# A change to a kernel

A Trainium2 kernel in raw Bass. Each change is traced through the code before it is run; then its result is given, and at the end why.

## The inputs

From the reference program:

~~~python
D_MODEL = 1024
BATCH = 1
SEQ = 512
DEPTH = 2
GLA_HEADS = 4
GLA_DK = D_MODEL // 2 // GLA_HEADS
GLA_DV = D_MODEL // GLA_HEADS
GLA_GATE_RANK = 16
GLA_TAU = 16.0
GLA_CHUNK = 64
SWA_HEADS = 16
SWA_KV_HEADS = 2
SWA_HD = 64
WINDOW = 128
SWA_BLOCK = 128
N_BUCKETS = 32
MAX_DISTANCE = 128
PEER_HEADS = 8
PEER_NKEYS = 128
PEER_NEXPERTS = PEER_NKEYS * PEER_NKEYS
PEER_QDIM = 256
PEER_TOPK = 16
PEER_TOKEN_BLOCK = 128
EPS = 1e-6
GLA_QK_W = GLA_HEADS * GLA_DK
GLA_V_W = GLA_HEADS * GLA_DV
SWA_Q_W = SWA_HEADS * SWA_HD
SWA_KV_W = SWA_KV_HEADS * SWA_HD
SPLIT_SIZES = (GLA_QK_W, GLA_QK_W, GLA_V_W, GLA_GATE_RANK, GLA_V_W, SWA_Q_W, SWA_KV_W, SWA_KV_W, D_MODEL, D_MODEL)
IN_W = GLA_QK_W * 2 + GLA_V_W * 2 + GLA_GATE_RANK + SWA_Q_W + SWA_KV_W * 2 + D_MODEL * 2
kernel_name = 'hybrid_gla_swa_peer_block'
_drawn_inputs = setup_inputs
def setup_inputs(seed: int = 0) -> dict:
    key = jax.random.key(seed)
    ks = jax.random.split(key, 21)
    f32 = jnp.float32
    nrm = lambda k, shape, s: jax.random.normal(k, shape, f32) * s
    L, D = DEPTH, D_MODEL
    return {
        'x': nrm(ks[0], (BATCH, SEQ, D), 1.0),
        'c': nrm(ks[1], (BATCH, D), 1.0),
        'w_ada': nrm(ks[2], (L, D, 6 * D), 0.5 * D ** -0.5),
        'b_ada': nrm(ks[3], (L, 6 * D), 0.02),
        'norm1_g': 1.0 + nrm(ks[4], (L, D), 0.02),
        'w_in': nrm(ks[5], (L, D, IN_W), D ** -0.5),
        'gla_gate_w2': nrm(ks[6], (L, GLA_GATE_RANK, GLA_QK_W), GLA_GATE_RANK ** -0.5),
        'gla_gate_b': nrm(ks[7], (L, GLA_QK_W), 0.1),
        'gla_norm_g': 1.0 + nrm(ks[8], (L, GLA_DV), 0.02),
        'swa_qnorm_g': 1.0 + nrm(ks[9], (L, SWA_HD), 0.02),
        'swa_knorm_g': 1.0 + nrm(ks[10], (L, SWA_HD), 0.02),
        'swa_sinks': nrm(ks[11], (L, SWA_HEADS), 0.5),
        'rel_bias': nrm(ks[12], (N_BUCKETS, SWA_HEADS), 0.2),
        'w_up_a': nrm(ks[13], (L, GLA_V_W, D), GLA_V_W ** -0.5),
        'w_up_b': nrm(ks[14], (L, SWA_Q_W, D), SWA_Q_W ** -0.5),
        'w_out': nrm(ks[15], (L, D, D), D ** -0.5),
        'norm2_g': 1.0 + nrm(ks[16], (L, D), 0.02),
        'peer_wq': nrm(ks[17], (L, D, PEER_HEADS * PEER_QDIM), D ** -0.5),
        'peer_subkeys': nrm(ks[18], (L, 2, PEER_NKEYS, PEER_QDIM // 2), (PEER_QDIM // 2) ** -0.5),
        'peer_u': nrm(ks[19], (L, PEER_NEXPERTS, D), D ** -0.5),
        'peer_v': nrm(ks[20], (L, PEER_NEXPERTS, D), 1.0),
    }
def setup_inputs(seed=0):
    import zlib
    import numpy as np
    out = dict(_drawn_inputs(seed))
    spreads = {}
    factors = {'gla_norm_g': 3.495, 'swa_qnorm_g': 7.51, 'swa_knorm_g': 6.515, 'swa_sinks': 53.692}
    for name, (base, spread) in spreads.items():
        noise = np.random.default_rng([zlib.crc32(name.encode()), seed]).standard_normal(out[name].shape)
        drawn = base * np.exp(spread * noise) if base else spread * noise
        out[name] = __import__('jax').numpy.asarray(drawn.astype(out[name].dtype))
    for name, factor in factors.items():
        out[name] = (out[name] * factor).astype(out[name].dtype)
    return out
~~~

## The kernel

This version passes the check below. Parts that the changes do not touch are left out, as marked.

~~~python
from contextlib import ExitStack
import numpy as np
import concourse.bass as bass
from concourse import mybir
ALU = mybir.AluOpType
ACT = mybir.ActivationFunctionType
F32 = mybir.dt.float32
F32R = mybir.dt.float32r
U32 = mybir.dt.uint32
AX_X = mybir.AxisListType.X
P = 128
DEPTH, SEQ, D = 2, 512, 1024
TT = SEQ // P
KC = D // P
# ... lines 15 to 20 left out
PH, NK, TOPK = 8, 128, 16
PICKS = PH * TOPK
DT = TT - 1
DSEQ = DT * P
VB = 6
RING = 8
SPLITS = 4
ROW0 = 9
FIRST_PAIRS = 6
EARLY_BANDS = 10
BAND_BANKS = (0, 1, 4, 5, 6, 7)
ROOTS = (8, 9, 0, 1, 2, 3, 4, 5, 6, 7)
ROOT_BANKS = (4, 5, 6, 7, 2, 3, 6, 7, 2, 3)
LOW0 = 28
# ... lines 35 to 40 stand in the diff
U_VE = U_U + NK
N_SPLIT = U_VE + NK
N_ADA1 = 2 * KC
N_ADA2 = N_ADA - N_ADA1
RAW = 4
FILL = [None if _i % 4 == 0 else U_MIXA + 3 + _i - _i // 4 for _i in range(SH)]
PER_ITEM = 12 * 3 * KC // SH
SWAPPED = {U_OUT - 3: U_OUT - 2, U_OUT - 2: U_OUT - 3}
def held(m):
    return SWAPPED[m] if m in SWAPPED else m
def streamed_at(m):
    return N_ADA2 * (m - 2) // (U_SQ - 2), N_ADA2 * (m - 1) // (U_SQ - 2)
ORDER_OF = []
for _l in range(DEPTH):
# ... lines 55 to 63 left out
    ORDER_OF.append(_o + [("w", m) for m in range(U_WQ + 2, N_SPLIT)])
START = [sum(len(o) for o in ORDER_OF[:_l]) for _l in range(DEPTH + 1)]
PLACE = [{u: START[_l] + p for p, u in enumerate(ORDER_OF[_l])} for _l in range(DEPTH)]
SLOT = [{u: p - NK * _l for u, p in PLACE[_l].items()} for _l in range(DEPTH)]
COPIES_M = 32
def copies_by(l, p):
    first, last = PLACE[l]["w", U_SQ] - START[l], PLACE[l]["w", U_MIXB] - START[l]
    return COPIES_M * min(max(p - first + 1, 0), last - first) // (last - first)
COLUMN_UNITS = ([(m, "act") for m in range(U_Q, U_V)] + [(m, "act") for m in range(U_SQ, U_MIXA)]
                + [(m, "act" if held(m) % 2 == 0 else "dve") for m in range(U_MIXA, U_OUT)]
                + [(m, "dve") for m in range(U_WQ, U_U)] + [(m, "act") for m in range(U_U, U_VE)])
ORDER = {m: n for n, (m, _) in enumerate(COLUMN_UNITS)}
DONE = {}
for _m, _e in COLUMN_UNITS:
    DONE[_m] = (_e, sum(1 for k, e in COLUMN_UNITS if e == _e and k <= _m))
ACT_DONE = sum(1 for _, e in COLUMN_UNITS if e == "act")
DVE_DONE = sum(1 for _, e in COLUMN_UNITS if e == "dve")
C_IDENT, C_IOTA, C_SCAN, C_CAUSAL, C_HEADS, C_ONES, N_CONST = 0, 128, 256, 768, 896, 1024, 1152
# ... lines 82 to 111 left out
def clears_by(l, p):
    first, last = PLACE[l]["w", U_SQ] - START[l], PLACE[l]["w", U_U - 8] - START[l]
    return CLEARS * min(max(p - first + 1, 0), last - first) // (last - first)
# ... lines 115 to 131 left out
def trunk(nc, stream, x_in, c_in, cols_in, rows_in, w2_in, sub_in, rel_in, onehot_in, mask_in, const_in,
          out):
    band_d = nc.dram_tensor("band_bias", (SH, P * 384), F32, kind="Internal").ap()
    act_d = nc.dram_tensor("expert_act", (NK * P * SEQ, 1), F32, kind="Internal").ap()
    act_units = act_d.rearrange("(i j t) o -> i j (t o)", i=NK, j=P)
# ... lines 137 to 141 left out
    def at(name, kb, shape, dt=F32):
        return nc.alloc_sbuf_tensor_at(name, shape, dt, offset=base + int(kb * 1024))
    x = at("x", 0, [P, TT, D])
    raw = at("raw", 16, [P, RAW, 1024])
    w_hi = at("w_hi", 32, [P, 2, 1024], F32R)
    w_lo = at("w_lo", 40, [P, 2, 1024], F32R)
    h_hi = at("h_hi", 48, [P, KC, SEQ], F32R)
    h_lo = at("h_lo", 64, [P, KC, SEQ], F32R)
# ... lines 150 to 156 left out
    Z = 95
# ... lines 158 to 206 left out
    cand = at("cand", Z + 64, [P, TT, 256])
    best = at("best", Z + 68, [P, TT, PH, TOPK])
    posi = at("posi", Z + 70, [P, TT, PH, TOPK], U32)
    half_i = at("half_i", Z + 72, [P, PICKS], U32)
    half_f = at("half_f", Z + 72.5, [P, PICKS])
    picked = at("picked", Z + 73, [P, 2, PICKS])
    gden = at("gden", Z + 74.5, [P, 16])
    match = at("match", Z + 76, [P, PH * TOPK, TOPK])
    pair_s = at("pair_s", Z + 84, [P, TT, 2, P])
    pair_t = at("pair_t", Z + 88, [P, TT, 2, TOPK])
    pair_i = at("pair_i", Z + 88.5, [P, TT, 2, TOPK], U32)
# ... lines 218 to 223 stand in the diff
    acts0 = at("acts0", Z + 25.5, [P, PICKS])
    gate_r = at("gate_r", Z + 26, [P, DT, PH, TOPK])
    gate_v = at("gate_v", Z + 28, [P, DT, PH, TOPK])
    gate_i = at("gate_i", Z + 29.5, [P, DT, PH, TOPK], U32)
    same = at("same", Z + 84, [P, DT * TOPK * (PICKS - TOPK)])
    gate_f = at("gate_f", Z + 106, [P, DT, PH, TOPK])
    zeros = at("zeros", Z + 100, [P, 512])
    g_hi = at("g_hi", Z + 0, [P, 2, 8, DSEQ], F32R)
    raw_more = at("raw_more", 48, [P, RING - RAW, 1024])
    w_hi_more = at("w_hi_more", 64, [P, SPLITS - 2, 1024], F32R)
    w_lo_more = at("w_lo_more", 72, [P, SPLITS - 2, 1024], F32R)
# ... lines 235 to 248 left out
    with ExitStack() as ctx:
        ps = ctx.enter_context(nc.psum_tensor("ps", [P, 8, 512], F32))
        def sem(name):
            return ctx.enter_context(nc.semaphore(name))
        raw_loaded = [sem(f"raw_loaded{b}") for b in range(RAW)]
        ada_used, hi_ready, lo_ready, unit_used = sem("ada_used"), sem("hi_ready"), sem("lo_ready"), sem("unit_used")
        c_loaded, ada_first_loaded = sem("c_loaded"), [sem(f"ada_first_loaded{b}") for b in range(KC)]
        band_loaded, mod_ready = sem("band_loaded"), sem("mod_ready")
        col_act, col_dve, row_done = sem("col_act"), sem("col_dve"), sem("row_done")
# ... lines 258 to 285 left out
        gel_stored = [sem("gel_stored0"), sem("gel_stored1")]
        ag_loaded, w_prod, w_hi_ready, w_ready = ([sem(f"ag_loaded{b}") for b in range(4)], sem("w_prod"),
                                                  sem("w_hi_ready"), sem("w_ready"))
        out_ready, out_stored, down_lo = sem("out_ready"), sem("out_stored"), sem("down_lo")
        tile_done, row_tile = sem("tile_done"), sem("row_tile")
        x_half, half_sq, xn_act = sem("x_half"), sem("half_sq"), sem("xn_act")
        down_stored, row_added = sem("down_stored"), sem("row_added")
        acts_got = [sem(f"acts_got{g}") for g in range(PH)]
        down_loaded = [sem(f"down_loaded{u}") for u in range(RING)]
        down_got = [sem(f"down_got{b}") for b in range(VB)]
        act_step, dve_step, fence = sem("act_step"), sem("dve_step"), sem("fence")
        w2_loaded = sem("w2_loaded")
        block = ctx.enter_context(nc.Block())
        def used(l, m):
# ... lines 300 to 305 stand in the diff
            return w_hi[:, n % SPLITS, :] if n % SPLITS < 2 else w_hi_more[:, n % SPLITS - 2, :]
        def down_low(n):
            return w_lo[:, n % SPLITS, :] if n % SPLITS < 2 else w_lo_more[:, n % SPLITS - 2, :]
        def logits_of(i):
            return logit[:, i % 3] if i % 3 < 2 else logit_2[:]
        def state_at(c, h):
            return state[:, c % 3, h, :] if c % 3 < 2 else state_2[:, h, :]
        def band_at(h):
            return band_a[:, h, :] if h < 10 else band_b[:, h - 10, :] if h < 15 else band_c[:, 0, :]
        def late_bands(c):
            return range(2 * c, 2 * c + 2) if 2 * c >= EARLY_BANDS else ()
# ... lines 317 to 319 left out
        def _(sp):
            def load(place, b):
                sp.dma_start(raw[:, b, :], stream[bass.ds(place, 1)].rearrange("o p f -> p (o f)")
                             ).then_inc(raw_loaded[b], 16)
            def load_split(l, m, b):
                sp.wait_ge(lo_ready, m + (l * U_VE - RAW + 1))
                load(m + (PLACE[l]["w", 0 + U_U] - U_U + N_ADA1), b)
            def load_down(l, n):
                if n < RAW:
                    sp.wait_ge(lo_ready, (l + 1) * U_VE - RAW + n + 1)
                elif n < RING:
                    sp.wait_ge(unit_used, used(l, U_VE - 1))
# ... lines 332 to 344 left out
            def load_listed(l, first, last):
                for p in range(first, last):
                    slot = SLOT[l][ORDER_OF[l][p]]
                    if p < RAW and l:
                        sp.wait_ge(down_lo, l * NK - RING + p + 1)
                    elif p >= RAW:
                        kind, k = ORDER_OF[l][p - RAW]
                        if kind == "w":
                            sp.wait_ge(lo_ready, l * U_VE + held(k) + 1)
                        else:
                            sp.wait_ge(ada_used, ada_count(l, k))
                    load(N_ADA1 + START[l] + p, slot % RAW)
# ... lines 357 to 381 left out
            for l in range(DEPTH):
                load_listed(l, 0 if l else 2, RAW)
                if l == 0:
                    bands = band_d.rearrange("h (p c) -> p h c", p=P)
                    load_listed(0, RAW, RAW + 2)
# ... lines 387 to 395 left out
                load_listed(l, RAW if l else RAW + 2, 2 * RAW)
# ... lines 397 to 400 left out
                load_listed(l, 2 * RAW, swa)
# ... lines 402 to 411 left out
                load_listed(l, swa, swa + RAW)
                at_item = swa + RAW
# ... lines 414 to 420 left out
                queries = PLACE[l]["w", U_WQ + RAW] - START[l]
# ... lines 422 to 424 left out
                load_listed(l, queries, queries + RAW)
                for m in range(U_WQ + 2 * RAW, U_U + 124):
                    load_split(l, m, m % RAW)
                    if 0 <= m - U_U < NK - COPIES_M:
                        copy_down(l, COPIES_M + m - U_U)
                def load_pair(pair, b):
                    src = bass.ds(pair * 2, 2)
                    sp.dma_start(a_in[:, b], act_units[src, :, P:SEQ].rearrange("i j t -> j i t")
# ... lines 433 to 437 left out
                load_split(l, U_U + 124, 0)
                for tt in range(DT):
                    sp.wait_ge(gate_put[tt], (l + 1) * PICKS * 16)
                for s in range(2):
                    sp.wait_ge(gel_stored[s], 16 * (l * (NK // 2) + 12) + 16)
                for b in range(4):
                    load_pair(b, b)
                for n in range(125, NK):
                    load_split(l, U_U + n, n % RAW)
                for n in range(RAW):
# ... lines 448 to 450 left out
                for n in range(RAW, RING):
                    load_down(l, n)
                for s in range(2):
                    sp.wait_ge(gel_stored[s], 16 + (l + 1) * (NK // 2) * 16)
# ... lines 455 to 465 left out
        def _(act):
            step = Chain(act, act_step)
            def copy(o, i):
                return act.activation(o, i, ACT.Copy)
            def split_at(l, m, r, s, b):
                act.wait_ge(raw_loaded[b], (r + 1) * 16)
                act.wait_ge(unit_used, used(l, m) - 2)
                copy(w_hi[:, s, :], raw[:, b, :]).then_inc(hi_ready, 1)
            def split_next(l, m):
                slot = SLOT[l]["w", held(m)]
                split_at(l, m, slot // RAW, m % 2, slot % RAW)
            def split_early(l, m):
                slot = SLOT[l]["w", m]
                act.wait_ge(raw_loaded[slot % RAW], (slot // RAW + 1) * 16)
                copy(w_hi[:, m, :], raw[:, slot % RAW, :]).then_inc(hi_ready, 1)
            def load_sqrt():
                act.activation(spare[:], const[:, C_ONES:C_ONES + 1], ACT.Sqrt)
            def split_down(l, n):
                act.wait_ge(down_loaded[n % RING], 16 * (l * (NK // RING) + n // RING + 1))
                act.wait_ge(unit_used, used(l, U_VE + n - SPLITS if n >= SPLITS else U_VE - 2 + min(n, 1)))
                copy(down_hi(n), down_raw(n)).then_inc(hi_ready, 1)
            def column_out(l, m, dst, func=ACT.Copy):
                act.activation(dst, ps[0:dst.shape[0], ORDER[m] % 2, :], func).then_inc(col_act, 1)
# ... lines 489 to 493 left out
            def rows_out(l, m):
# ... lines 495 to 498 left out
                for tt in range(TT):
                    if tt < TT - 1:
                        act.wait_ge(row_tile, (l * 4 + g) * (TT - 1) + tt + 1)
                    else:
                        act.wait_ge(unit_used, used(l, m))
                    act.activation(dst[:, tt, w], ps[:, 4 + tt, :], ACT.Copy if m < U_R else ACT.Silu).then_inc(row_done, 1)
            def after_unit(l, m):
                if m in (U_V + 3, U_V + 7, U_R + 3, U_R + 7):
                    rows_out(l, m)
                act.wait_ge(unit_used, used(l, m))
# ... lines 509 to 511 left out
                elif m < U_LR:
                    column_out(l, m, k_g[:, m - U_K, :])
                elif m == U_LR:
                    column_out(l, m, lrT[:])
                elif m in range(U_SQ, U_SV):
                    square(l, m)
                    column_out(l, m, qT_s[:, m - U_SQ, :] if m < U_SK else kT_s[:, m - U_SK, :])
                elif m == U_SV:
                    column_out(l, m, vT_s[:])
                elif m in range(U_MIXA, U_MIXB, 2):
# ... lines 522 to 525 left out
                elif held(m) in range(U_MIXB, U_OUT, 2):
# ... lines 527 to 541 left out
            def second_squares(k, first, last):
                for tt in range(first, last):
# ... lines 544 to 546 left out
            def first_norm():
                for h in range(EARLY_BANDS):
                    act.wait_ge(band_mm, h + 1)
                    copy(band_at(h), ps[:, BAND_BANKS[h % len(BAND_BANKS)], 0:384]).then_inc(band_out, 1)
# ... lines 551 to 561 left out
                for c in range(KC):
# ... lines 563 to 570 left out
                    copy(h_hi[:, c, :], hf[:, c % 4, :]).then_inc(hhi_ready, 1)
                    for h in late_bands(c):
                        act.wait_ge(band_mm, h + 1)
                        copy(band_at(h), ps[:, 2 + h % 2, 0:384]).then_inc(band_out, 1)
            def norm(k):
# ... lines 576 to 587 left out
                def upper(c):
# ... lines 589 to 592 left out
                    copy(h_hi[:, c, :], hf[:, c % 4, :]).then_inc(hhi_ready, 1)
# ... lines 594 to 600 left out
            def transposed_hi(dst, count):
                for c in range(KC):
                    act.wait_ge(tr_mm, count // 2 + c + 1)
                    copy(dst[:, c, :], ps[:, 4 + c % 4, :]).then_inc(tr_hi, 1)
            act.sem_inc(gel_stored[0], 16)
            act.sem_inc(gel_stored[1], 16)
# ... lines 607 to 615 left out
            for l in range(DEPTH):
# ... lines 617 to 637 left out
                def keep_tail(h):
                    act.wait_ge(tail_mm, l * GH + h + 1)
                    copy(ktail[:, h], ps[:, 0, :].rearrange("p (a b) -> p a b", a=TT)).then_inc(tail_ready, 1)
                for m in range(U_V, U_SQ):
# ... lines 642 to 645 left out
                    elif n in (1, 3, 5, 7):
# ... lines 647 to 665 left out
                def keep_pT(i):
# ... lines 667 to 669 left out
                    copy(pT[:, i % 2], ps[:, 6:8, :].rearrange("p a (b c) -> p (a b) c", b=4)).then_inc(pT_ready, 1)
# ... lines 671 to 681 left out
                def keep_ob(g):
                    act.wait_ge(os_mm, l * SH + 2 * g + 2)
                    copy(ob_hi[:, g, :], ps[:, 2 + g % 2, :]).then_inc(tr_hi, 1)
# ... lines 685 to 689 left out
                for i in range(SH + 1):
                    if i == 0:
                        after_unit(l, U_MIXA + 3)
                    elif FILL[i - 1]:
# ... lines 694 to 702 left out
                def keep_mixed(first, last):
                    for c in range(first, last):
                        act.wait_ge(mixed_sum, l * KC + c + 1)
                        copy(h_hi[:, c, :], mixedT[:, c, :]).then_inc(mixed_hi, 1)
# ... lines 707 to 723 left out
                copy(sub_hi[:], sub_raw[:]).then_inc(subhi_ready, 1)
                def keep_scores(n):
                    act.wait_ge(score_mm, l * 16 + n + 1)
                    copy(scores[:, :, n, :], ps[:, 2 + n % 2, :].rearrange("p (a b) -> p a b", a=TT)
                         ).then_inc(score_ready, 1)
                for m in range(U_WQ, U_U):
                    n = m - U_WQ
                    act.wait_ge(unit_used, used(l, m))
                    split_next(l, m + 2)
                    if n >= 2:
                        act.wait_ge(score_mm, l * 16 + n - 1)
                    copy(q_hi[:, n % 2, :], ps[:, ORDER[m] % 2, :]).then_inc(qhi_ready, 1)
# ... lines 736 to 756 stand in the diff
                        if e0 + b in EXP_AT:
                            g = EXP_AT.index(e0 + b)
                            act.wait_ge(gexp_in, l * 4 + g + 1)
# ... lines 760 to 770 stand in the diff
                experts(0, 4, 124, pair_hi)
                split_down(l, 2)
                split_down(l, 3)
                for n in range(NK - 1):
                    act.wait_ge(unit_used, used(l, U_VE + n))
                    if n + SPLITS < NK:
                        split_down(l, n + SPLITS)
                    elif l < DEPTH - 1 and n < NK - 2:
                        split_early(l + 1, n + SPLITS - NK)
                    if l < DEPTH - 1 and n == NK - 3:
                        load_sqrt()
                    for j in pairs_lowered_at(n + 2):
                        pair_hi(j)
                if l < DEPTH - 1:
                    first_squares(2 * l + 2)
# ... lines 786 to 791 stand in the diff
                pool.tensor_tensor(w_lo[:, s, :], raw[:, b, :], w_hi[:, s, :].bitcast(F32), ALU.subtract
                                   ).then_inc(lo_ready, 1)
            def fetch_act(k):
                pool.indirect_dma_start(out=acts0[:, k:k + 1], out_offset=None, in_=act_d,
                                        in_offset=bass.IndirectOffsetOnAxis(ap=e_act[:, k:k + 1], axis=0)
                                        ).then_inc(acts_got[k // TOPK], 16)
            def put_gate(l, n):
                h, tt, c = n // (DT * TOPK), n // TOPK % DT, n % TOPK
                if tt == 0 and c == 0:
                    pool.wait_ge(picked_ready, l * PH + h + 1)
                if c == 0 and h:
                    pool.wait_ge(gate_put[tt], 16 * (l * PICKS + h * TOPK))
                pool.indirect_dma_start(out=gate_d[l],
                                        out_offset=bass.IndirectOffsetOnAxis(ap=gate_i[:, tt, h, c:c + 1], axis=0),
                                        in_=gate_v[:, tt, h, c:c + 1], in_offset=None
                                        ).then_inc(gate_put[tt], 16)
            def fetch_row(l, k):
                if k >= VB:
                    pool.wait_ge(row_added, l * PICKS + k - VB + 1)
                pool.indirect_dma_start(out=down[k % VB][:], out_offset=None, in_=down_d[l],
                                        in_offset=bass.IndirectOffsetOnAxis(ap=e_row[:, k:k + 1], axis=0)
                                        ).then_inc(down_got[k % VB], 16)
            for l in range(DEPTH):
                for m in range(U_U):
                    if m in (U_WQ, U_WQ + 1) or (l == 0 and m < 2):
                        continue
                    if m == U_WQ + 2 or (l == 0 and m == 2):
                        pool.wait_ge(lo_ready, l * U_VE + m)
# ... lines 820 to 831 stand in the diff
                for s in range(2):
                    pool.wait_ge(gel_stored[s], 16 + (l + 1) * (NK // 2) * 16)
                for k in range(TOPK):
                    fetch_act(k)
                for k in range(PICKS):
                    fetch_row(l, k)
                    if k + TOPK < PICKS:
# ... lines 839 to 853 stand in the diff
                steps = [(kk, tt) for kk in range(2) for tt in range(tiles)]
                if by_tile:
                    steps = [(kk, tt) for tt in range(tiles) for kk in range(2)]
                for kk, tt in steps:
                    if free and kk == 0:
                        pe.wait_ge(free, before + tt + 1)
                    w = slice(kk * 512, kk * 512 + 512)
                    t = slice(tt * P, tt * P + P)
                    first, last = opens and q == 0 and kk == 0, closes and q == 3 and kk == 1
                    o = ps[:, bank0 + tt, :]
                    pe.matmul(o, sta_hi[:, 2 * q + kk, t], hi[:, w], start=first, stop=False)
                    pe.matmul(o, sta_hi[:, 2 * q + kk, t], lo[:, w], start=False, stop=False)
                    mm = pe.matmul(o, sta_lo[:, 2 * q + kk, t], hi[:, w], start=False, stop=last)
                    if by_tile and kk == 1 and tt < tiles - 1:
                        mm.then_inc(by_tile, 1)
                mm.then_inc(unit_used, 1)
            def column(l, m, mov_hi, mov_lo, width=P, arriving=None, before=0):
                pe.wait_ge(lo_ready, l * U_VE + m + 1)
                n = ORDER[m]
                if n >= 2:
                    eng, count = DONE[COLUMN_UNITS[n - 2][0]]
                    if eng == "act":
# ... lines 876 to 882 stand in the diff
                    if m == U_Q:
                        ready = dict(arriving=h_ready, before=2 * l * KC)
                    if m in range(U_MIXA + 1, U_MIXB, 2):
                        mov = (oa_hi, oa_lo)
                        if m == U_MIXA + 1:
                            ready = dict(arriving=tr_done, before=l * 2 * KC)
                    elif held(m) in range(U_MIXB + 1, U_OUT, 2):
                        mov = (ob_hi, ob_lo)
                        if m == U_MIXB + 1:
                            ready = dict(arriving=tr_done, before=l * 2 * KC + KC)
                    column(l, m, *mov, width=16 if m == U_LR else P, **ready)
                else:
                    j, q = (m - U_V) // 4, (m - U_V) % 4
                    pe.wait_ge(lo_ready, l * U_VE + m + 1)
                    row_unit(q, 4, w_hi[:, m % 2, :], w_lo[:, m % 2, :], h_hi, h_lo, by_tile=row_tile if q == 3 else None,
                             free=row_done if q == 0 and j else None, before=l * 16 + 4 * j - 4)
            def norm_chunk(k, c):
                if c >= 4:
                    pe.wait_ge(hf_act if c % 2 else hf_ready, k * 4 + (c - 4) // 2 + 1)
                for tt in range(TT):
                    if c == 0:
                        pe.wait_ge(*((xn_act, k + 1) if tt == 2 else (xn_ready, k * 3 + min(tt, 2) + 1)))
                    mm = pe.transpose(ps[:, 4 + c % 4, tt * P:(tt + 1) * P], xn[:, tt, c * P:(c + 1) * P], ident)
                mm.then_inc(xT_mm, 1)
# ... lines 907 to 909 left out
            def first_units():
# ... lines 911 to 923 left out
                for c in range(KC):
# ... lines 925 to 931 left out
                    if c == 0:
                        pe.wait_ge(lo_ready, 2)
                    w = slice(c * P, c * P + P)
                    for u in range(2):
                        o = ps[:, u, :]
                        pe.matmul(o, w_hi[:, u, w], h_hi[:, c, :], start=c == 0, stop=False)
                        pe.matmul(o, w_lo[:, u, w], h_hi[:, c, :], start=False, stop=False)
                        mm = pe.matmul(o, w_hi[:, u, w], h_lo[:, c, :], start=False, stop=c == KC - 1)
                        if c == KC - 1:
                            mm.then_inc(unit_used, 1)
            def transposed(src, count):
                for c in range(KC):
                    if c >= 4:
                        pe.wait_ge(tr_done, count + c - 3)
                    for tt in range(TT):
                        mm = pe.transpose(ps[:, 4 + c % 4, tt * P:(tt + 1) * P], src[:, tt, c * P:(c + 1) * P], ident)
                    mm.then_inc(tr_mm, 1)
            pe.sem_inc(unit_used, 2)
            pe.wait_ge(consts_loaded, 16 * 2)
            first_units()
            for l in range(DEPTH):
# ... lines 953 to 957 left out
                pe.wait_ge(col_act, l * ACT_DONE + DONE[U_LR][1])
# ... lines 959 to 963 left out
                def tail(h):
# ... lines 965 to 968 left out
                    for p in range(TT):
                        mm = pe.transpose(ps[:, 0, p * P:(p + 1) * P], k_g[:, h, p * P:(p + 1) * P], ident)
                    mm.then_inc(tail_mm, 1)
# ... lines 972 to 979 left out
                def updates(l, p, half):
# ... lines 981 to 983 left out
                    for h in (2 * half, 2 * half + 1):
                        for e in range(2 if p < TT - 1 else 1):
                            r = slice(64 * e, 64 * e + 64)
                            mm = pe.matmul(ps[:, 4 + e, h % 2 * 256:h % 2 * 256 + 256], ktail[r, h, p, :],
                                           v_g[r, p, h * DV:(h + 1) * DV], start=True, stop=True)
                    mm.then_inc(upd_mm, 1)
                for p in range(TT):
# ... lines 991 to 996 left out
                    for h in range(GH):
                        mm = pe.matmul(ps[:, 6, h * P:(h + 1) * P], kinv[:, h, p * P:(p + 1) * P],
                                       q_g[:, h, p * P:(p + 1) * P], start=True, stop=True)
                    mm.then_inc(attn_mm, 1)
# ... lines 1001 to 1017 left out
                    for h in range(GH):
# ... lines 1019 to 1025 left out
                        mm = pe.matmul(o[64:128], q_g[:, h, t0 + 64:t0 + 128], state_at(2 * p + 1, h), start=False, stop=True,
                                       skip_group_check=True)
                    mm.then_inc(o_mm, 1)
# ... lines 1029 to 1031 left out
                for b in range(TT):
                    mm = pe.transpose(ps[:, 3, b * P:(b + 1) * P], vT_s[:, b * P:(b + 1) * P], ident)
                mm.then_inc(vs_mm, 1)
# ... lines 1035 to 1038 left out
                def roots(first, last):
                    for n in range(first, last):
# ... lines 1041 to 1045 left out
                def logits(i):
# ... lines 1047 to 1049 left out
                    for b in (2 * half, 2 * half + 1):
                        for hh in range(2):
                            r, o = slice(HD * hh, HD * hh + HD), ps[:, 4 + hh, b % 2 * 256:b % 2 * 256 + 256]
                            q = qT_s[r, g, b * P:(b + 1) * P]
                            if b == 0:
                                mm = pe.matmul(o[:, 128:256], q, kT_s[r, g // 4, 0:P], start=True, stop=True)
                            else:
                                mm = pe.matmul(o, q, kT_s[r, g // 4, (b - 1) * P:(b + 1) * P], start=True, stop=True)
                    mm.then_inc(logit_mm, 1)
                def probs(i):
# ... lines 1060 to 1063 left out
                    for hh in range(2):
                        for j in range(1 - i % 2, 4):
                            mm = pe.transpose(ps[:, 6 + hh, j * P:j * P + P],
                                              lg[:, 2 * hh + j // 2, j % 2 * P:j % 2 * P + P], ident)
                    mm.then_inc(pT_mm, 1)
                def values(i):
# ... lines 1070 to 1074 left out
                    for b in (2 * half, 2 * half + 1):
                        for side in range(0 if b else 1, 2):
                            for hh in range(2):
                                o = ps[HD * hh:HD * hh + HD, 2 + g % 2, b * P:b * P + P]
                                mm = pe.matmul(o, v_s[:, b - 1 + side, kv], pT[:, i % 2, 4 * hh + b % 2 * 2 + side, :],
                                               start=side == 0 or b == 0, stop=side == 1, skip_group_check=True)
                    mm.then_inc(os_mm, 1)
                def fill(i):
                    for n in range(i * PER_ITEM, (i + 1) * PER_ITEM):
                        m, c, term = U_MIXA + 4 + n // (3 * KC), n // 3 % KC, n % 3
                        mov_hi, mov_lo = (oa_hi, oa_lo) if m % 2 != U_MIXA % 2 else (h_hi, h_lo)
                        bank = ORDER[m] % 2
                        o, w = ps[:, bank, :], slice(c * P, c * P + P)
                        if n % (3 * KC) == 0:
                            pe.wait_ge(lo_ready, l * U_VE + m + 1)
                            eng, count = DONE[COLUMN_UNITS[ORDER[m] - 2][0]]
                            if eng == "act":
                                pe.wait_ge(col_act, l * ACT_DONE + count)
                            else:
                                pe.wait_ge(col_dve, l * DVE_DONE + count)
                        if term == 0:
                            pe.matmul(o, w_hi[:, m % 2, w], mov_hi[:, c, :], start=c == 0, stop=False)
                        elif term == 1:
                            pe.matmul(o, w_lo[:, m % 2, w], mov_hi[:, c, :], start=False, stop=False)
                        else:
                            mm = pe.matmul(o, w_hi[:, m % 2, w], mov_lo[:, c, :], start=False, stop=c == KC - 1)
                            if c == KC - 1:
                                mm.then_inc(unit_used, 1)
# ... lines 1103 to 1122 left out
                for m in range(U_MIXB + 1, U_OUT):
                    unit(l, m)
                    if m == U_MIXB + 1:
                        pe.wait_ge(diag_ready, l + 1)
                        for j in range(16):
                            mm = pe.matmul(ps[:, 4 + j // 4, j % 4 * P:j % 4 * P + P], const[:, C_ONES:C_ONES + P],
                                           diag[:, j, :], start=True, stop=True)
                        mm.then_inc(grow_mm, 1)
                for m in range(U_OUT, U_WQ):
                    q, j = (m - U_OUT) % 4, (m - U_OUT) // 4
                    pe.wait_ge(lo_ready, l * U_VE + m + 1)
                    if j == 0:
                        pe.wait_ge(mixed_ready, l * KC + 2 * q + 2)
                    row_unit(q, 4, w_hi[:, m % 2, :], w_lo[:, m % 2, :], h_hi, h_lo, by_tile=tile_done if q == 3 else None,
                             free=row_dve if q == 0 and j else None, before=l * TT)
                norm(2 * l + 1)
                def score(n):
# ... lines 1140 to 1145 left out
                    for tt in range(TT):
                        t = slice(tt * P, tt * P + P)
                        o = ps[:, 2 + n % 2, t]
                        pe.matmul(o, q_hi[:, n % 2, t], sub_hi[:, k], start=True, stop=False)
                        pe.matmul(o, q_hi[:, n % 2, t], sub_lo[:, k], start=False, stop=False)
                        mm = pe.matmul(o, q_lo[:, n % 2, t], sub_hi[:, k], start=False, stop=True)
                    mm.then_inc(score_mm, 1)
                for n in range(16):
                    column(l, U_WQ + n, h_hi, h_lo, arriving=None if n else h_ready, before=(2 * l + 1) * KC)
                    if n:
                        score(n - 1)
                def experts(i, n, first, extra=None):
                    for b in range(4):
# ... lines 1159 to 1170 stand in the diff
                            pe.wait_ge(w_ready, g * 4 + (l * 64 + u + 1))
                        pe.wait_ge(down_lo, g * 8 + (l * NK + u + 1))
                        row_unit(u % 4, 2 + u // 4 * DT, down_hi(u), down_low(u), g_hi[:, s], g_lo[:, s], DT, opens, closes,
                             tile_done if closes and u == 7 else None)
                sum_group(0, 0, opens=True)
                sum_group(1, 1)
                with pe.Fori(1, 7) as i:
                    sum_group(i * 2, 0)
                    sum_group(i * 2 + 1, 1)
                sum_group(14, 0)
                sum_group(15, 1, closes=True)
        @block.vector
        def _(dve):
# ... lines 1184 to 1232 left out
            def lower(l, m, b):
                dve.wait_ge(hi_ready, l * N_SPLIT + m + 1)
                tt_op(w_lo[:, b, :], raw[:, SLOT[l]["w", held(m)] % RAW, :], w_hi[:, b, :].bitcast(F32), ALU.subtract
                      ).then_inc(lo_ready, 1)
            def query_lower(l, b):
                lower(l, U_WQ + b, b)
            def norm_lo(k, c):
                dve.wait_ge(hhi_ready, k * KC + c + 1)
                tt_op(h_lo[:, c, :], hf[:, c % 4, :], h_hi[:, c, :].bitcast(F32), ALU.subtract).then_inc(h_ready, 1)
            def transposed_lo(dst, hi, count):
                for c in range(KC):
                    dve.wait_ge(tr_hi, count + c + 1)
                    tt_op(dst[:, c, :], ps[:, 4 + c % 4, :], hi[:, c, :].bitcast(F32), ALU.subtract).then_inc(tr_done, 1)
# ... lines 1246 to 1250 left out
            def streamed_modulation(l, n, silu):
                slot = SLOT[l]["a", n]
                dve.wait_ge(raw_loaded[slot % RAW], 16 * (slot // RAW + 1))
                modulation_unit(raw[:, slot % RAW, :], silu, n)
# ... lines 1255 to 1265 left out
            def modulation(l, first, count, ready):
                dve.wait_ge(ada_used, ready)
                w = slice(first, first + count)
                step(tt_op(mod[:, w], mod[:, w], cols[:, l, V_BADA + first:V_BADA + first + count], ALU.add))
                a, v = (8, V_N1) if first == 0 else (32, V_N2)
                step(dve.scalar_tensor_tensor(out=mod[:, a:a + 8], in0=mod[:, a:a + 8], scalar=1.0,
                                              in1=cols[:, l, v:v + 8], op0=ALU.add, op1=ALU.mult))
            def decay_of(l, h):
# ... lines 1274 to 1277 left out
                step(tt_op(tmp[:, 2, :], tmp[:, 1, :], soft_of(h), ALU.subtract))
# ... lines 1279 to 1282 left out
                tt_op(tmp[:, 4, :].rearrange("p (c t) -> p c t", t=CHUNK), last, chunks, ALU.subtract).then_inc(decay, 1)
# ... lines 1284 to 1291 left out
            def gated_a(l, c):
                m = U_MIXA + 2 * c + 1
                dve.wait_ge(unit_used, used(l, m))
                dve.wait_ge(col_act, l * ACT_DONE + DONE[m - 1][1])
                tt_op(mixedT[:, c, :], ps[:, ORDER[m] % 2, :], sig_a[:, c % 2, :], ALU.mult).then_inc(col_dve, 1)
            for l in range(DEPTH):
# ... lines 1298 to 1369 left out
                def rooted(first, last):
                    for n in range(first, last):
# ... lines 1372 to 1378 left out
                def ob_lower(g):
                    dve.wait_ge(tr_hi, l * 2 * KC + KC + g + 1)
                    tt_op(ob_lo[:, g, :], ps[:, 2 + g % 2, :], ob_hi[:, g, :].bitcast(F32), ALU.subtract
# ... lines 1382 to 1433 left out
                def mixed_lower(first, last):
                    for c in range(first, last):
                        dve.wait_ge(mixed_hi, l * KC + c + 1)
                        tt_op(h_lo[:, c, :], mixedT[:, c, :], h_hi[:, c, :].bitcast(F32), ALU.subtract
                              ).then_inc(mixed_ready, 1)
                for c in range(KC):
                    if c == 6:
                        mixed_lower(0, 6)
                    elif c == 7:
                        mixed_lower(6, 7)
                    m = held(U_MIXB + 2 * c + 1)
                    dve.wait_ge(unit_used, used(l, m))
                    dve.wait_ge(col_act, l * ACT_DONE + DONE[held(U_MIXB + 2 * c)][1])
# ... lines 1447 to 1449 left out
                    dve.wait_ge(col_dve, l * DVE_DONE + DONE[m][1])
# ... lines 1451 to 1460 left out
                for m in range(U_OUT, U_WQ):
                    if (m - U_OUT) % 4 == 3:
                        dh = (m - U_OUT) // 4
                        w = slice(dh * 512, dh * 512 + 512)
                        for tt in range(TT):
                            if tt < TT - 1:
                                dve.wait_ge(tile_done, l * (2 * TT - 2 + DT - 1) + dh * (TT - 1) + tt + 1)
                            else:
                                dve.wait_ge(unit_used, used(l, m))
# ... lines 1470 to 1477 left out
                dve.wait_ge(x_ready, (2 * l + 1) * TT)
                norm(2 * l + 1)
                query_lower(l, 1)
                if l < DEPTH - 1:
                    modulation(l + 1, 0, N_ADA1, ada_count(l, N_ADA1 - 1))
                dve.wait_ge(subhi_ready, l + 1)
                tt_op(sub_lo[:], sub_raw[:], sub_hi[:].bitcast(F32), ALU.subtract).then_inc(sub_ready, 1)
                lowered = LOW0
                def lower_next():
                    nonlocal lowered
                    if lowered == LOW0:
# ... lines 1489 to 1496 stand in the diff
                        ins = dve.max(tops(j)[:, 0:8], vals(j))
                    settle(ins)
                    between()
                    for j in range(count):
                        ins = dve.match_replace(rest_v(j), tops(j)[:, 0:8], vals(j), LOWEST)
                    settle(ins)
                    between()
                    for j in range(count):
                        ins = dve.max(tops(j)[:, 8:16], rest_v(j))
                        dve.max_index(idx(j)[:, 0:8], tops(j)[:, 0:8], vals(j))
                    settle(ins)
# ... lines 1508 to 1519 left out
                for m in range(U_WQ, U_U):
                    n = m - U_WQ
                    dve.wait_ge(qhi_ready, l * 16 + n + 1)
                    tt_op(q_lo[:, n % 2, :], ps[:, ORDER[m] % 2, :], q_hi[:, n % 2, :].bitcast(F32), ALU.subtract
# ... lines 1524 to 1540 left out
                def choose(g, between=lambda: None):
# ... lines 1542 to 1544 left out
                    tt_op(best[:, :, hs, :], best[:, :, hs, :], tops.unsqueeze(3).to_broadcast([P, TT, 2, TOPK]), ALU.subtract
# ... lines 1546 to 1612 left out
                while lowered < 124:
# ... lines 1614 to 1618 left out
                def pair_lo(j):
                    g, kk = j // 4, j % 4
                    dve.wait_ge(w_hi_ready, l * 64 + j + 1)
                    tt_op(g_lo[:, g % 2, 2 * kk:2 * kk + 2, :], a_in[:, kk], g_hi[:, g % 2, 2 * kk:2 * kk + 2, :].bitcast(F32),
                          ALU.subtract).then_inc(w_ready, 1)
                def split_down(n):
                    dve.wait_ge(hi_ready, l * N_SPLIT + U_VE + n + 1)
                    tt_op(down_low(n), down_raw(n), down_hi(n).bitcast(F32), ALU.subtract).then_inc(down_lo, 1)
# ... lines 1627 to 1645 left out
                split_down(0)
                pair_lo(2)
                split_down(1)
                pair_lo(3)
                rows_n = 0
                for n in range(NK):
                    if n + 2 < NK:
                        split_down(n + 2)
                    if n == ROW0:
                        dve.wait_ge(col_act, (l + 1) * ACT_DONE)
# ... lines 1656 to 1666 left out
                    if n == NK - 4:
                        dve.wait_ge(unit_used, used(l, U_VE + NK - 5))
# ... lines 1669 to 1676 left out
                for tt in range(1, TT):
                    if tt < TT - 1:
                        dve.wait_ge(tile_done, l * (2 * TT - 2 + DT - 1) + 2 * TT - 2 + tt)
                    else:
                        dve.wait_ge(unit_used, used(l, U_VE + NK - 1))
# ... lines 1682 to 1687 left out
def lay_out(x, c, w_ada, b_ada, norm1_g, w_in, gla_gate_w2, gla_gate_b, gla_norm_g, swa_qnorm_g, swa_knorm_g,
# ... lines 1689 to 1703 left out
    at = np.cumsum([0, 512, 512, 1024, 16, 1024, 1024, 128, 128, 1024, 1024])
    for l in range(DEPTH):
# ... lines 1706 to 1712 left out
        split = np.concatenate(units)
        for (kind, k), place in PLACE[l].items():
            if kind == "a":
                stream[N_ADA1 + place] = ada_units[l if k >= N_ADA1 else l + 1, k]
            elif k < U_U:
                stream[N_ADA1 + place] = split[k]
        o = N_ADA1 + PLACE[l]["w", U_U]
# ... lines 1720 to 1745 left out
~~~

## The check

Each version is built for the chip and then run in the instruction-level simulator with its race detector on. The run must end, and the outputs must be finite and agree with the reference within bounds. A version can fail by a data race, a semaphore race, a deadlock, NaN or inf, wrong values, a read of memory that it has not written, or a refusal by the build. The simulator fills memory that was never written with NaN and refuses most reads of bytes that still belong to an earlier tile. The race detector takes semaphore waits and drains, with what follows from them, as order. Queue order serves between TensorE's matmuls and transposes, except in the row-tile case below; on another engine it does not order a compute instruction's write after an earlier compute instruction's read, whatever the distance. It also counts as data races, when nothing orders them, two engines on one PSUM bank and 32-partition quadrant, reads included; two matmuls from different row tiles of one tiling mode into one bank and quadrant; and two Pool instructions in which different Q7 cores both read or both write the same 16 partitions, the cores being counted from each operand's start partition. A wait on an engine's compute instruction covers its earlier compute instructions. Most reads of SBUF or PSUM bytes last written under another tensor's name are refused, padding included.

## Change 1, to the kernel above

~~~diff
--- before.py
+++ after.py
@@ -35,6 +35,7 @@
 SCATTER0 = 12
 EXP_AT = (7, 18, 31, 47)
 CLEARS = 48
+LAST4 = NK - 4
 N_ADA = 6 * KC
 U_Q, U_K, U_LR, U_V, U_R, U_SQ, U_SK, U_SV, U_MIXA, U_MIXB = 0, 4, 8, 9, 17, 25, 33, 35, 36, 52
 U_OUT, U_WQ, U_U = 68, 76, 92
@@ -218,6 +219,9 @@
     pair_r = at("pair_r", Z + 89, [P, TT, 2, P])
     e_id = at("e_id", Z + 75, [P, TT, 32])
     shift = at("shift", Z + 75.5, [P, DT, 32])
+    w_hi_up = at("w_hi_up", Z + 36, [P, 2, 1024], F32R)
+    w_lo_up2 = at("w_lo_up2", Z + 44, [P, 1024], F32R)
+    w_lo_up3 = at("w_lo_up3", Z + 108, [P, 1024], F32R)
     e_act = at("e_act", Z + 24, [P, PICKS], U32)
     e_row = at("e_row", Z + 24.5, [P, PICKS], U32)
     gate0 = at("gate0", Z + 25, [P, PICKS])
@@ -300,6 +304,12 @@
             return l * N_SPLIT + m + 3
         def ada_count(l, n):
             return N_ADA1 + l * N_ADA + (n - N_ADA1 if n >= N_ADA1 else N_ADA2 + n) + 1
+        def up_slot(u):
+            return u % 4 if u < LAST4 else u % 2
+        def up_hi(u):
+            return w_hi[:, up_slot(u), :] if up_slot(u) < 2 else w_hi_up[:, up_slot(u) - 2, :]
+        def up_lo(u):
+            return (w_lo[:, 0, :], w_lo[:, 1, :], w_lo_up2[:], w_lo_up3[:])[up_slot(u)]
         def down_raw(n):
             return raw[:, n % RING, :] if n % RING < RAW else raw_more[:, n % RING - RAW, :]
         def down_hi(n):
@@ -736,21 +746,28 @@
                     if n:
                         keep_scores(n - 1)
                 keep_scores(15)
-                def experts(i, n, first, extra=None):
+                def split_up(i, n, u):
+                    act.wait_ge(raw_loaded[u % RAW], (i * (n // RAW) + ((SLOT[l]["w", U_U] + u) // RAW + 1)) * 16)
+                    copy(up_hi(u), raw[:, u % RAW, :]).then_inc(hi_ready, 1)
+                def experts(i, n, first, extra=None, opens=False):
                     for b in range(4):
-                        mm = i * n + (U_U + first + b)
-                        act.wait_ge(unit_used, used(l, mm))
-                        if first + b + 2 < NK:
-                            split_at(l, mm + 2, i * (n // RAW) + (SLOT[l]["w", U_U] + first + b + 2) // RAW, b % 2,
-                                     (b + 2) % RAW)
-                        else:
-                            split_down(l, first + b + 2 - NK)
-                        act.wait_ge(gel_stored[b % 2], i * (n * 8) + 16 * (l * NK + first + b - b % 2) // 2 + 16)
+                        u = first + b
+                        act.wait_ge(unit_used, used(l, i * n + (U_U + u)))
+                        act.wait_ge(gel_stored[b % 2], i * (n * 8) + 16 * (l * NK + u - b % 2) // 2 + 16)
                         act.activation(gel[:, b % 2, :], ps[:, b % 2, :], ACT.Gelu_apprx_tanh).then_inc(col_act, 1)
+                        if opens and b == 0:
+                            split_up(i, n, 2)
+                            split_up(i, n, 3)
+                        if u < LAST4 - 2:
+                            split_up(i, n, u + 4)
+                        elif LAST4 <= u < NK - 2:
+                            split_up(i, n, u + 2)
+                        elif u >= NK - 2:
+                            split_down(l, u + 2 - NK)
                         if extra:
                             extra(b)
-                        act.wait_ge(col_act, i * n + (l * ACT_DONE + DONE[U_U][1] + first + b))
-                        act.dma_start(act_units[bass.ds(i * n + (first + b), 1)].rearrange("o j t -> j (o t)"),
+                        act.wait_ge(col_act, i * n + (l * ACT_DONE + DONE[U_U][1] + u))
+                        act.dma_start(act_units[bass.ds(i * n + u, 1)].rearrange("o j t -> j (o t)"),
                                       gel[:, b % 2, :]).then_inc(gel_stored[b % 2], 16)
                 def gate_exp(e0):
                     def extra(b):
@@ -760,11 +777,12 @@
                             picks = best[:, :, 2 * g:2 * g + 2, :]
                             act.activation(picks, picks, ACT.Exp).then_inc(gexp, 1)
                     return extra
-                experts(0, 4, 0)
+                experts(0, 4, 0, opens=True)
                 for e0 in range(4, 52, 4):
                     experts(0, 4, e0, gate_exp(e0))
-                with act.Fori(13, 31) as i:
+                with act.Fori(13, 30) as i:
                     experts(i, 4, 0)
+                experts(0, 4, 120)
                 def pair_hi(j):
                     act.wait_ge(w_prod, l * 64 + j + 1)
                     copy(g_hi[:, j // 4 % 2, j % 4 * 2:j % 4 * 2 + 2, :], a_in[:, j % 4]).then_inc(w_hi_ready, 1)
@@ -786,6 +804,9 @@
                     second_squares(2 * l + 2, 0, TT)
         @block.gpsimd
         def _(pool):
+            def split_up(l, i, n, u):
+                pool.wait_ge(hi_ready, i * n + (l * N_SPLIT + U_U + u + 1))
+                pool.tensor_tensor(up_lo(u), raw[:, u % RAW, :], up_hi(u).bitcast(F32), ALU.subtract).then_inc(lo_ready, 1)
             def split(hi, b, s=None):
                 s = b % 2 if s is None else s
                 pool.wait_ge(hi_ready, hi + 1)
@@ -820,12 +841,12 @@
                     split(l * N_SPLIT + m, SLOT[l]["w", held(m)] % RAW, m % 2)
                 with pool.Fori(0, SCATTER0 // RAW) as i:
                     for b in range(RAW):
-                        split(i * RAW + (l * N_SPLIT + U_U + b), b)
+                        split_up(l, i, RAW, b)
                 pool.wait_ge(gate_cleared, (l + 1) * CLEARS * 16)
                 lowered = SCATTER0
                 for n in range(DT * PICKS):
                     if n % 2 == 0 and lowered < LOW0:
-                        split(l * N_SPLIT + U_U + lowered, lowered % RAW)
+                        split_up(l, 0, RAW, lowered)
                         lowered += 1
                     put_gate(l, n)
                 pool.wait_ge(down_stored, (l + 1) * NK * 16)
@@ -839,15 +860,15 @@
                         fetch_act(k + TOPK)
         @block.tensor
         def _(pe):
-            def column_unit(m, bank, s, mov_hi, mov_lo, width=P, arriving=None, before=0):
+            def column_unit(bank, sta_hi, sta_lo, mov_hi, mov_lo, width=P, arriving=None, before=0):
                 o = ps[0:width, bank, :]
                 for c in range(KC):
                     if arriving:
                         pe.wait_ge(arriving, before + c + 1)
                     w = slice(c * P, c * P + width)
-                    pe.matmul(o, w_hi[:, s, w], mov_hi[:, c, :], start=c == 0, stop=False)
-                    pe.matmul(o, w_lo[:, s, w], mov_hi[:, c, :], start=False, stop=False)
-                    mm = pe.matmul(o, w_hi[:, s, w], mov_lo[:, c, :], start=False, stop=c == KC - 1)
+                    pe.matmul(o, sta_hi[:, w], mov_hi[:, c, :], start=c == 0, stop=False)
+                    pe.matmul(o, sta_lo[:, w], mov_hi[:, c, :], start=False, stop=False)
+                    mm = pe.matmul(o, sta_hi[:, w], mov_lo[:, c, :], start=False, stop=c == KC - 1)
                 mm.then_inc(unit_used, 1)
             def row_unit(q, bank0, hi, lo, sta_hi, sta_lo, tiles=TT, opens=True, closes=True, by_tile=None, free=None,
                          before=0):
@@ -876,7 +897,7 @@
                         pe.wait_ge(col_act, l * ACT_DONE + count)
                     else:
                         pe.wait_ge(col_dve, l * DVE_DONE + count)
-                column_unit(m, n % 2, m % 2, mov_hi, mov_lo, width, arriving, before)
+                column_unit(n % 2, w_hi[:, m % 2, :], w_lo[:, m % 2, :], mov_hi, mov_lo, width, arriving, before)
             def unit(l, m):
                 if m in ORDER:
                     mov, ready = (h_hi, h_lo), {}
@@ -1159,12 +1180,13 @@
                         e = i * n + (first + b)
                         pe.wait_ge(lo_ready, e + (l * U_VE + U_U + 1))
                         pe.wait_ge(col_act, e + (l * ACT_DONE + DONE[U_U][1] - 2))
-                        column_unit(None, b % 2, b % 2, h_hi, h_lo)
+                        column_unit(b % 2, up_hi(first + b), up_lo(first + b), h_hi, h_lo)
                         if extra:
                             extra(b)
                 experts(0, 4, 0, lambda b: score(15) if b == 0 else None)
-                with pe.Fori(1, NK // 4) as i:
+                with pe.Fori(1, LAST4 // 4) as i:
                     experts(i, 4, 0)
+                experts(0, 4, LAST4)
                 def sum_group(g, s, opens=False, closes=False):
                     for u in range(8):
                         if u < 4:
@@ -1489,8 +1511,8 @@
                         dve.wait_ge(lo_ready, l * U_VE + U_U + LOW0)
                     if lowered < NK:
                         dve.wait_ge(hi_ready, l * N_SPLIT + U_U + lowered + 1)
-                        tt_op(w_lo[:, lowered % 2, :], raw[:, lowered % RAW, :], w_hi[:, lowered % 2, :].bitcast(F32),
-                              ALU.subtract).then_inc(lo_ready, 1)
+                        tt_op(up_lo(lowered), raw[:, lowered % RAW, :], up_hi(lowered).bitcast(F32), ALU.subtract
+                              ).then_inc(lo_ready, 1)
                         lowered += 1
                 def top16(vals, rest_v, tops, idx, count, between=lambda: None):
                     for j in range(count):
~~~

### Trace

1. Hunks in order.
 - `LAST4 = NK - 4` = 124.
 - New SBUF tensors: `w_hi_up` (two 4 KiB rows, Z+36 to Z+44), `w_lo_up2` (Z+44 to Z+48), `w_lo_up3` (Z+108 to Z+112).
 - `up_slot/up_hi/up_lo`: four slots for units u < 124, two from 124.
 - ACT `experts`: splitting moves behind the Gelu, four units ahead; semaphores `raw_loaded`, `hi_ready`, `unit_used`, `col_act`, `gel_stored`.
 - ACT trips: Fori(13, 30), then a static call at 120.
 - Pool: `split_up` replaces `split` for units 0 to 27.
 - PE: `column_unit` takes stationary operands; Fori(1, 31), then a static call at 124.
 - DVE `lower_next` uses `up_hi/up_lo`.

2. Are the split indices a gapless sequence? The query loop ends with `split_next(l, m + 2)` for m = U_U-1, so units 0 and 1 sit in `w_hi` slots 0 and 1 (U_U = 92 is even). At u=0, `opens` gives units 2 and 3, then `split_up(i, n, u + 4)` gives 4. u=1 gives 5, and so on: u=119 gives 123, u=120 gives 124, u=121 gives 125. u=122 and 123 meet neither `u < LAST4 - 2` nor `LAST4 <= u`. u=124 gives 126, u=125 gives 127, u=126 gives down 0, u=127 gives down 1. One `hi_ready` increment each, in unit order, so the Pool and DVE waits at U_U+u+1 name the right copy.

3. Do the dynamic trips match? ACT static calls cover 0 to 51; Fori(13, 30) covers 52 to 119; then 120 and 124. In trip 13, b=0: the unit is 52, the split is `split_up(i, 4, 4)`, and the raw wait is (13 + (SLOT+4)//4 + 1)*16. The removed line computed the same count as `i * (n // RAW) + (SLOT + unit)//RAW`, then added 1. Trips have length 4, the slots have period 4, and every slot address is static. The last dynamic trip, 29, has units 116 to 119 and splits 120 to 123. PE Fori(1, 31) covers 4 to 123 with slots b; the static call at 124 uses slots 0, 1, 0, 1. Pool covers 12 units in three trips, then 12 to 27. The three engines agree, the PSUM bank stays b % 2, and the wait at `col_act` still orders the Gelu of e-2 before bank reuse.

4. Is a stationary slot overwritten while PE reads it? ACT waits `unit_used >= used(l, U_U+u)`, which is unit u complete (offset 3 = unit itself + the two from `pe.sem_inc(unit_used, 2)`), before writing u+4, whose slot held u. Middle case: unit 56 goes to slot 0 after 52. Seam: 124 goes to slot 0 after 120, 125 to slot 1 after 121, 126 to slot 0 after 124, 127 to slot 1 after 125. Down 0 and 1 wait for units 126 and 127 through `split_down`. Units 2 and 3 open new slots. The low halves follow: Pool and DVE write `up_lo(u)` only after `hi_ready` of u, which ACT raised after that same `unit_used` wait. The added order is carried by waits, not by queue position.

5. Is raw overwritten early or awaited in a cycle? `load_split` for unit u+4 waits for lowering of u. ACT reaches `split_up(u+4)` after unit u ran, hence after u was lowered, so the load's own wait is met. Unit 2 needs the lowering of query unit U_U-2, and unit 3 that of U_U-1; both precede unit 0 on PE.

6. Does the tail of SP now deadlock? Unit 125 is loaded only after `gate_put`, `gel_stored` and four `load_pair`. Formerly ACT asked for 125 at u=123; now it does at u=121, before storing u=121. `gel_stored` at 16*(l*64+12)+16 needs stores near the first two dozen units, long done. `gate_put` needs Pool's 384 scatters, which need `picked_ready`. Printed DVE lowering runs `while lowered < 124`, needing hi copies up to 123; these exist from u=119, and 120 to 123 have their raws loaded before the gate waits. Raw 125 needs lowering of 121, also available. Nothing printed in that chain needs Gelu 122. The rest of `load_pair` and DVE lines 1614 to 1618 are left out.

7. Does `gate_exp` close a cycle? EXP_AT is 7, 18, 31, 47. At u=31 ACT has issued hi 35 before waiting for `gexp_in`, against 33 formerly. A DVE interleaving of `lower_next` therefore finds more hi copies available, not fewer. The split in front of that wait needs raw 35, whose load needs lowering 31, already implied by `unit_used`. Closed.

8. Does `lo_ready` mix producers? Pool raises it through unit 27; DVE at `lowered == LOW0` waits for l*U_VE+U_U+28 before raising 28. Although hi copies now arrive earlier, that wait keeps DVE behind Pool. No early count arises.

9. Who else owns the new bytes? Printed neighbours: gates end at Z+31, `cand` starts at Z+64, `same` spans Z+84 to Z+105 (21 KiB), `gate_f` Z+106 to Z+107.5. None touches Z+36 to Z+48 or Z+108 to Z+112. Lines 158 to 206 and 235 to 248 are left out, so `scores`, `gel`, `a_in` and `g_lo` cannot be placed. Query operands, if there, are finished: ACT's `keep_scores(15)` waits for `score_mm` 16 before experts start. Slots 2 and 3 are last read by units 122 and 123, and the tail returns to two slots; anything ordered behind `pair_hi` (after unit 124) may reuse the bytes. A DMA into `a_in` has no such order, were it placed there; nothing printed places it there.

10. Space: Z+112 is 207 KiB past `base`; the Trainium skill's SBUF page gives about 208 KiB usable. In bytes 207*1024 = 211968 against about 212,800, leaving about 800 if `base` counts from the start of usable space. `base` is left out.

11. Operands: `w_lo_up2[:]` and `w_lo_up3[:]` are [P, 1024] F32R, written by Pool or DVE in SBUF, and sliced `[:, w]` to 128 columns. Both DVE inputs start at partition 0. ACT writes `w_hi_up` under its own name before each lowering reads it, with `bitcast(F32)` as before. Pool touches no PSUM. `split_at` and `split` retain their other callers.

12. Does the later Gelu/split order disturb stores? The store still waits on `col_act` for Gelu u, and the next Gelu of the same `gel` slot waits for `gel_stored`. No change in values: the three products per chunk are the same operands.

13. Weighing: counts, slots, seam and cycles all close on printed lines. The riskiest new access is ACT's write of `w_hi_up` slot 0 for unit 2 in the left-out part of the SBUF map; its reuse is closed by `act.wait_ge(unit_used, used(l, i * n + (U_U + u)))`, and its last use by the return to two slots at 124. The residual risk is an unseen alias giving a data race. The forecast is a pass.

Verdict before the run: it passes the check (chance of passing: 77 in 100).

### Result

The version passed the check. It also gave the right result on a Trainium2 chip.

## Why change 1 passed

A near version failed with a data race:

~~~text
RaceCondition: Single-core race (core 0)
READ(raw_50) without proper synchronization with prior op WRITE(raw_50) that updates raw_loaded2 to 800, but this READ only waited on raw_loaded2 >= 784. The prior op is SDMA packets on HWDGE queue of SP (qSPDynamicHW) engines 0,1,2,3,4,5,6,7,8,9,10,11,12,13,14,15 (#374 on engine 0).
Prior Instruction I-751 :  SP DMACopy wait:S[lo_ready]>=147 out=[dt.float32@raw_50_set+2048:[[4096, 128], [1, 1024]]] in=[dt.float32@in_stream_dram_set+28049408:[[1024, 128], [1, 1024]]] queue=qSPDynamicHW mode=Copy oob_is_err=True cce_op=AluOpType.bypass single_packet=False ant_dge_precooked=True  update:S[raw_loaded2]+=16
[cut]
~~~

From that version to this one:

~~~diff
--- before.py
+++ after.py
@@ -749,7 +749,6 @@
                 def split_up(i, n, u):
                     act.wait_ge(raw_loaded[u % RAW], (i * (n // RAW) + ((SLOT[l]["w", U_U] + u) // RAW + 1)) * 16)
-                    act.wait_ge(unit_used, used(l, i * n + (U_U + u)) - (4 if u < LAST4 else 2))
                     copy(up_hi(u), raw[:, u % RAW, :]).then_inc(hi_ready, 1)
-                def experts(i, n, first, extra=None):
+                def experts(i, n, first, extra=None, opens=False):
                     for b in range(4):
                         u = first + b
@@ -757,5 +756,5 @@
                         act.wait_ge(gel_stored[b % 2], i * (n * 8) + 16 * (l * NK + u - b % 2) // 2 + 16)
                         act.activation(gel[:, b % 2, :], ps[:, b % 2, :], ACT.Gelu_apprx_tanh).then_inc(col_act, 1)
-                        if u == 0:
+                        if opens and b == 0:
                             split_up(i, n, 2)
                             split_up(i, n, 3)
@@ -779,5 +778,5 @@
                             act.activation(picks, picks, ACT.Exp).then_inc(gexp, 1)
                     return extra
-                experts(0, 4, 0)
+                experts(0, 4, 0, opens=True)
                 for e0 in range(4, 52, 4):
                     experts(0, 4, e0, gate_exp(e0))
~~~

The easiest place to break is the extra pair of copies that opens the four-slot ring. Inside `act.Fori(13, 30)` the call is `experts(i, 4, 0)`, so `first` is 0 and `u` runs 0 to 3 on every trip; `u` alone cannot identify unit 0. `if opens and b == 0:`, with `opens=True` only on `experts(0, 4, 0, opens=True)`, keeps units 2 and 3 to one copy each.

The near version tested `if u == 0:`, which is also true in the loop. At i = 13 it copies unit 54 a second time. The message fits: `lo_ready` >= 147 is 92 + 58 - 4 + 1, the load of unit 58 into raw row 2 once unit 54 is lowered. That load brings `raw_loaded2` to 800 (50 × 16). The READ waited for 784 (49 × 16), unit 54's own load, so unit 58's write is unordered with it. The READ's instruction is cut, but it is likely this repeated ACT copy.

The removed `unit_used` wait was not needed: `experts` already waits for unit u, the last holder of the slot, before copying u + 4 (u + 2 at u = 124 and 125), and unit 0's wait covers units 2 and 3. The deciding rule, from the check and the message, is that a read and a write of one raw row must be ordered, by semaphore waits or drains and what follows from them.

The trace in hindsight. Steps 2 and 3 decide it: step 2 makes one `hi_ready` increment per unit in order, and step 3 gives trip 13's first split as `split_up(i, 4, 4)`, unit 56. Recounted, 13 × 4 + 4 = 56, and trips 13 to 29 cover 52 to 119. The trace relied on `opens` staying false in the loop without testing it, which is the point the near version broke; its riskiest access in step 13 was the buffer map instead. Steps 6, 9 and 10 rested partly on left-out lines; for this check the pass settles their doubts over the tail wait cycle, aliasing and space.

To carry over. When a helper serves both unrolled calls and a runtime loop, check any one-time prologue guarded by a Python-side index: inside the loop that index restarts every trip, so the guard must be tied to the first call.
